# A change to a kernel

A Trainium2 kernel in raw Bass. Each change is traced through the code before it is run; then its result is given, and at the end why.

## The inputs

From the reference program:

~~~python
D_MODEL = 1024
BATCH = 1
SEQ = 1024
DEPTH = 2
N_META = 16
D_MIX = 1024
FOURIER_HEADS = 4
FOURIER_HEAD_DIM = 64
D_FOURIER = FOURIER_HEADS * FOURIER_HEAD_DIM
POOL_WINDOWS = (2, 4, 8, 16)
N_POOL_GROUPS = 4
POOL_GROUP_DIM = 64
D_POOL = N_POOL_GROUPS * POOL_GROUP_DIM
MLA_HEADS = 4
QK_NOPE_DIM = 128
QK_ROPE_DIM = 64
V_HEAD_DIM = 128
D_ATTN = MLA_HEADS * V_HEAD_DIM
Q_LORA_RANK = 384
KV_LORA_RANK = 256
ROPE_THETA = 10000.0
QUERY_BLOCK = 128
NORM_EPS = 1e-6
IN_SIZES = (D_FOURIER, D_FOURIER, D_POOL, D_POOL, Q_LORA_RANK, KV_LORA_RANK, QK_ROPE_DIM, D_ATTN)
D_IN = 2 * D_FOURIER + 2 * D_POOL + Q_LORA_RANK + KV_LORA_RANK + QK_ROPE_DIM + D_ATTN
DEPTH_2 = 1
PLE_DIM = 256
N_BRANCHES = 4
BRANCH_WIDTH = D_MODEL // 4
HEAD_DIM = 64
N_HEADS = BRANCH_WIDTH // HEAD_DIM
S5_GROUP_CH = 16
S5_GROUPS = BRANCH_WIDTH // S5_GROUP_CH
S5_STATE = 64
RWKV_DECAY_LORA = 64
RWKV_AAA_LORA = 64
RWKV_GATE_LORA = 128
D_FF = 4 * D_MODEL
QBLOCK = 128
LN_EPS = 1e-5
def setup_inputs(seed=0):
    out = dict(first_inputs(seed))
    for name, value in second_inputs(seed + 1).items():
        if name != "x":
            out[name + "_2"] = value
    return out
def setup_inputs(seed=0):
    import zlib
    import numpy as np
    out = dict(_drawn_inputs(seed))
    spreads = {}
    factors = {'q_norm_w': 3.501, 'kv_norm_w': 2.747}
    for name, (base, spread) in spreads.items():
        noise = np.random.default_rng([zlib.crc32(name.encode()), seed]).standard_normal(out[name].shape)
        drawn = base * np.exp(spread * noise) if base else spread * noise
        out[name] = __import__('jax').numpy.asarray(drawn.astype(out[name].dtype))
    for name, factor in factors.items():
        out[name] = (out[name] * factor).astype(out[name].dtype)
    return out
~~~

## The kernel

This version passes the check below. Parts that the changes do not touch are left out, as marked.

~~~python
from contextlib import ExitStack, contextmanager
from functools import partial
import math
import numpy as np
import concourse.bass as bass
from concourse import mybir
F32 = mybir.dt.float32
I32 = mybir.dt.int32
FR = mybir.dt.float32r
ACT = mybir.ActivationFunctionType
ALU = mybir.AluOpType
AX = mybir.AxisListType.X
# ... lines 13 to 38 left out
class Core:
    def __init__(self, nc, ctx):
        self.nc = nc
        self.ctx = self.whole = ctx
        self.psum = ctx.enter_context(nc.psum_tensor("psum", [P, 8, 512], F32))
        self.named = {}
        self.phases, self.spent, self.opened = 0, (ExitStack(), []), None
        self.tensors = 0
    def sb(self, name, shape, dt=F32, align=64):
        self.tensors += 1
        over = -(-(-self.nc.sbuf_base // 32) * 32) % align
        if over:
            self.ctx.enter_context(self.nc.sbuf_tensor(f"fill_{self.tensors}", [P, over // 4], F32))
        return self.ctx.enter_context(self.nc.sbuf_tensor(f"{name}_{self.tensors}", shape, dt))
    def pair(self, name, shape):
        align = 2048 if shape[-1] == T2 else 64
        hi, lo = self.sb(name + "_hi", shape, FR, align), self.sb(name + "_lo", shape, FR, align)
        return (lambda k: hi[:, k, :]), (lambda k: lo[:, k, :])
    def place(self, name, shape, at, dt=F32):
        base = -(-self.nc.sbuf_base // 32) * 32
        with self.scope():
            if at > base:
                self.tensors += 1
                self.ctx.enter_context(self.nc.sbuf_tensor(f"fill_{self.tensors}", [P, (at - base) // 4], F32))
# ... lines 63 to 97 left out
class Slots:
    def __init__(self, kept, early):
        self.kept, self.early = kept, early
    def __getitem__(self, key):
        rows, m, cols = key
# ... lines 103 to 105 left out
class Mix:
    def __init__(self, rows, last):
        self.rows, self.last = rows, last
# ... lines 109 to 111 left out
class Weights:
    def __init__(self, core, tiles):
        self.core, self.tiles, self.taken = core, tiles, 0
        split = 2 * KT * P * 4
        self.sums = core.place("w_sum", [P, 2, KT, P], -(-core.nc.sbuf_base // 512) * 512 + 2 * split)
        self.raw = core.sb("w_raw", [P, 2, KT, P], align=512)
        self.hi = core.sb("w_hi", [P, 2, KT, P], FR, 512)
        self.lo = core.sb("w_lo", [P, 2, KT, P], FR, 512)
        self.loaded = [core.sem("w_loaded0"), core.sem("w_loaded1")]
        self.hi_done, self.split_done = core.sem("w_hi_done"), core.sem("w_split_done")
        self.tile_done = core.sem("tile_done")
        self.acc_free = [core.sem("acc_free0"), core.sem("acc_free1")]
# ... lines 124 to 126 left out
    def load(self, sp, g):
        if g < len(self.tiles):
            if g >= 2:
                sp.wait_ge(self.split_done, g - 1)
            sp.dma_start(self.raw[:, g % 2], self.tiles[g]).then_inc(self.loaded[g % 2], 16)
# ... lines 132 to 143 left out
    def product(self, g, k, acc, hi, lo, nch, ch, kt=KT):
        nc = self.core.nc
        for part, (w, x) in enumerate(((self.hi, hi), (self.hi, lo), (self.lo, hi))):
# ... lines 147 to 157 left out
        part = FirstTile(core, g0, acc[g0 % 2], hi, lo, nch, ch, src, x_hi, x_lo)
# ... lines 159 to 212 left out
class FirstTile:
    def __init__(self, core, g, acc, hi, lo, nch, ch, src, x_hi, x_lo):
        self.core, self.g, self.acc, self.hi, self.lo, self.nch, self.ch = core, g, acc, hi, lo, nch, ch
        self.src, self.x_hi, self.x_lo = src, x_hi, x_lo
        self.done = 0
        all_but_last = slice(0, (nch - 1) * ch)
        self.pieces = [(k, slice(0, nch * ch)) for k in range(KT - 1)]
        self.pieces += [(KT - 1, all_but_last), (KT - 1, slice((nch - 1) * ch, nch * ch))]
# ... lines 221 to 242 left out
class ScaledProducts:
    AHEAD = 4
    def __init__(self, core, n, hi, lo, src, scale, nch, ch, r, r_cols, rows, sq, follows):
        self.core, self.n, self.hi, self.lo, self.src, self.scale = core, n, hi, lo, src, scale
        self.nch, self.ch, self.r, self.r_cols = nch, ch, r, r_cols
        self.rows, self.sq = rows, sq
        self.ahead = self.AHEAD if follows else 0
        self.squares = [KT - 1] if follows else list(range(KT))
        self.sums_at = 3 if follows else KT - 1
# ... lines 252 to 257 left out
    def sync(self, sp, up_to=None, first=0):
# ... lines 259 to 300 left out
        self.core.nc.vector.scalar_tensor_tensor(out=self.lo(k), in0=self.src(k), scalar=self.scale(k),
                                                 in1=self.hi(k).bitcast(F32), op0=ALU.mult, op1=ALU.subtract) \
# ... lines 303 to 338 left out
    def vector_tile(self, dve, m, dst, scale=1.0):
# ... lines 340 to 361 left out
        rows = InputRows(core, core.nc.vector, slots, more, row_step, sems[-2:])
# ... lines 363 to 483 left out
class PairedProducts:
    A11, A12, S2, S1, S3, S4, A22 = range(7)
    BANKS = (7, 2, 5, 3, 4, 0, 1, 6)
    U, X, V, W = range(4)
# ... lines 488 to 491 left out
    def __init__(self, core, io, hi, lo):
        self.core, self.io, self.hi, self.lo, self.w = core, io, hi, lo, core.weights
        self.quarters = core.place("pair_rows", [P, 6, CH2], 31680)
        self.other = core.place("pair_w", [P, 2, KT, P], S5Inputs.FIN_AT)
        self.temps = core.place("pair_w_sums", [P, 2, KT // 2, P], 188416)
        t_at = 57344
        self.t_hi = core.place("t_hi", [P, 4, KT // 2, CH2], t_at, FR)
        self.t_lo = core.place("t_lo", [P, 4, KT // 2, CH2], t_at + 16 * KT // 2 * CH2, FR)
        self.t_raw = core.place("t_raw", [P, 4, KT // 2, CH2], t_at + 16 * KT // 2 * CH2)
        self.n = len(PAIRS2)
        self.slots, self.before, last = [], [], {}
        for x in range(7 * self.n):
            s = (x + 2) % 4 if x < 7 * self.n // 2 else (x + 2 - 7 * self.n) % 4
            self.slots.append(s)
            self.before.append(last.get(s))
            last[s] = x
    def begin(self, rows, scale, r, wait_plain, semaphores):
        self.rows, self.scale, self.r, self.wait_plain = rows, scale, r, wait_plain
# ... lines 510 to 539 left out
    def load(self, sp, p):
        for n in range(2):
            sp.dma_start(self.raw(p)[:, n], w_tile(self.io, "w_branches_in")(PAIRS2[p][n])) \
                .then_inc(self.pw_in[p % 2], 16)
    def loaded(self, eng, p):
        eng.wait_ge(self.pw_in[p % 2], 32 * (p // 2 + 1))
    def store(self, sp, p, i, step):
        m = PAIRS2[p][0 if i in (self.X, self.V) else 1]
        cols = slice(0, CH2) if i in (self.X, self.U) else slice(CH2, T2)
        sp.wait_ge(self.step, self.STEPS * p + step)
        sp.dma_start(self.io["proj2"][m][:, cols], self.quarter(p, i)).then_inc(self.stored[(4 * p + i) % 6], 16)
    def all_stored(self, eng):
        uses = 4 * self.n
        for n in range(6):
            eng.wait_ge(self.stored[n], 16 * ((uses - n + 5) // 6))
# ... lines 555 to 565 left out
    def scalar_weight(self, act, x):
        p, j = divmod(x, 7)
        if j in (self.S1, self.S3, self.S2, self.S4):
            act.wait_ge(self.w_sums, 4 * p + (self.S1, self.S3, self.S2, self.S4).index(j) + 1)
        else:
            self.loaded(act, p)
        if self.before[x] is not None:
            act.wait_ge(self.done, self.before[x] + 1)
        self.core.nc.scalar.activation(self.ring(self.w.hi, x), self.source(x), ACT.Copy).then_inc(self.w_hi_done, 1)
    def scalar_copy(self, act, p):
        act.wait_ge(self.done, 7 * p + 1)
# ... lines 577 to 579 left out
    def pool_weight(self, pool, x):
        pool.wait_ge(self.w_hi_done, x + 1)
        self.core.nc.gpsimd.tensor_tensor(self.ring(self.w.lo, x), self.source(x),
                                          self.ring(self.w.hi, x).bitcast(F32), ALU.subtract) \
            .then_inc(self.w_lo_done, 1)
    def bank(self, p, j):
        return self.BANKS[(7 * p + j) % 8]
    def tensor_pair(self, pe, p):
        nc = self.core.nc
        for j in range(7):
            x = 7 * p + j
            pe.wait_ge(self.w_lo_done, x + 1)
# ... lines 592 to 599 left out
            for kk in range(KT // 2):
# ... lines 601 to 603 left out
                if p == 0 and j in (self.S1, self.S3, self.S2, self.A22):
                    pe.wait_ge(self.t_lo_done, 4 * kk + (self.S1, self.S3, self.S2, self.A22).index(j) + 1)
# ... lines 606 to 608 left out
            last.then_inc(self.done, 1)
# ... lines 610 to 627 left out
    def vector_weights(self, dve, p):
        nc, raw, half = self.core.nc, self.raw(p), KT // 2
        if p:
            dve.wait_ge(self.w_lo_done, 7 * (p - 1) + self.S1 + 1)
# ... lines 632 to 638 left out
    def vector_last_weight(self, dve, p):
        raw, half = self.raw(p), KT // 2
        dve.wait_ge(self.w_lo_done, 7 * p + self.A12 + 1)
# ... lines 642 to 644 left out
    def vector_add(self, dve, p, j, dst, src):
        dve.wait_ge(self.done, 7 * p + j + 1)
        self.core.nc.vector.tensor_tensor(self.quarter(p, dst), self.core.psum[:, self.bank(p, j), :],
                                          self.quarter(p, src), ALU.add).then_inc(self.step, 1)
    def vector_scale(self, dve, p, i):
        m = PAIRS2[p][0 if i in (self.X, self.V) else 1]
        cols = slice(META, META + CH2) if i in (self.X, self.U) else slice(META + CH2, META + T2)
        scale = ATT_SCALE if m in range(P_ATT, P_FORGET, 3) else 1.0
        self.core.nc.vector.scalar_tensor_tensor(out=self.quarter(p, i), in0=self.quarter(p, i), scalar=scale, in1=self.r[:, cols],
                                                 op0=ALU.mult, op1=ALU.mult).then_inc(self.step, 1)
    def vector_first(self, dve, p):
        before = self.STEPS * p
# ... lines 657 to 666 left out
        before = self.STEPS * p
# ... lines 668 to 679 left out
def branch_products(core, io, hi, lo, stage, sq, h_all, vecs, r, ones, pairs, s5, coming, comes_first):
# ... lines 681 to 687 left out
    with core.phase(*x.SEMAPHORES, "stored0", "stored1", "h_normed", "h_stored", "next_in", *PairedProducts.SEMAPHORES,
                    *s5.SEMAPHORES) as (block, *sems):
        stored0, stored1, h_normed, h_stored, next_in = sems[n:n + 5]
        n_pair = n + 5 + len(PairedProducts.SEMAPHORES)
        pairs.begin(row, lambda k: vecs[:, k:k + 1], r, lambda eng, n: x.wait_read_out(eng, plain - n), sems[n + 5:n_pair])
        s5.begin(sems[n_pair:])
        ready = comes_first(x, *sems[:n])
        stored = [stored0, stored1]
        g0 = x.g0
        def keep_row(sp, k):
            sp.wait_ge(h_normed, k + 1)
            sp.dma_start(io["h_kept"][k], row(k)).then_inc(h_stored, 16)
        @block.sync
        def _(sp):
# ... lines 702 to 706 left out
            pairs.load(sp, 1)
            sp.wait_ge(w.split_done, g0 + plain)
            pairs.load(sp, 0)
            sp.wait_ge(h_normed, 1)
            s5.sync_parameters(sp, io)
# ... lines 712 to 727 stand in the diff
            sp.wait_ge(next_in, 16 * len(coming))
        @block.gpsimd
        def _(pool):
            for g in range(g0 + 1, g0 + plain):
                w.split(pool, g)
            for n in range(7 * pairs.n):
                pairs.pool_weight(pool, n)
# ... lines 735 to 742 stand in the diff
                x.tensor_tile(pe, m, ones)
            for p in range(pairs.n):
                pairs.tensor_pair(pe, p)
        @block.scalar
        def _(act):
            def store(m):
                x.wait_read_out(act, m)
                act.dma_start(io["proj2"][PLAIN2[m]], stage[:, m % 2, :]).then_inc(stored[m % 2], 16)
            x.scalar_start(act, ready)
            pairs.scalar_rows(act, x.x_lo)
            store(0)
            pairs.scalar_sums(act, 0)
            store(1)
            pairs.scalar_sums(act, 1)
            pairs.scalar_sums(act, 2)
            store(2)
            pairs.scalar_sums(act, 3)
            act.wait_ge(w.tile_done, g0 + plain - 1)
            pairs.scalar_weight(act, 0)
            pairs.scalar_weight(act, 1)
            store(3)
# ... lines 764 to 769 stand in the diff
            for p in range(pairs.n):
# ... lines 771 to 781 stand in the diff
            def tile(m):
                if m >= 2:
                    dve.wait_ge(stored[m % 2], 16 * (m // 2))
# ... lines 785 to 789 left out
            s5.vector(dve)
            def norm_row(k):
                nc.vector.tensor_tensor(row(k), row(k), r[:, META:META + T2], ALU.mult).then_inc(h_normed, 1)
# ... lines 793 to 800 left out
            norm_row(0)
            tile(3)
            norm_row(1)
            norm_row(2)
            tile(4)
            norm_row(3)
            for p in range(pairs.n):
                pairs.vector_last_weight(dve, p)
                if p + 1 == pairs.n:
                    dve.wait_ge(pairs.w_lo_done, 7 * p + pairs.S1 + 1)
                    s5.vector_in(dve, 0)
                pairs.vector_first(dve, p)
                if p + 1 < pairs.n:
# ... lines 814 to 838 stand in the diff
        self.pairs, self.stored_rows, self.h_stored = pairs, stored_rows, h_stored
    def stored(self, eng):
        for b in range(2):
            eng.wait_ge(self.stored_rows[b], 16 * ((len(PLAIN2) + 1 - b) // 2))
        self.pairs.all_stored(eng)
    def h_kept(self, eng):
        eng.wait_ge(self.h_stored, 16 * KT)
    def multiplied(self, eng):
        eng.wait_ge(self.pairs.done, 7 * self.pairs.n)
    def read_out(self, eng):
        eng.wait_ge(self.pairs.step, self.pairs.STEPS * self.pairs.n)
class GateTiles:
    def __init__(self, core, io, hi, lo, r, stage):
        self.core, self.io, self.hi, self.lo, self.r, self.stage = core, io, hi, lo, r, stage
        self.g0 = core.weights.take(N_GATES)
        self.piece = self.half_read = self.half_stored = self.split_next = 0
        self.two = False
        self.first_done, self.first_read = core.sem("gate_first_done"), core.sem("gate_first_read")
        self.stored = [core.sem("gate_stored0"), core.sem("gate_stored1")]
# ... lines 858 to 881 left out
    def vector(self, dve):
# ... lines 883 to 889 left out
        if x >= 2:
            dve.wait_ge(self.stored[c], 16 * t)
# ... lines 892 to 895 left out
    def sync(self, sp, tiles):
        w = self.core.weights
        for t in range(self.half_stored // 2, self.half_stored // 2 + tiles):
# ... lines 899 to 901 left out
            sp.dma_start(self.io["gates_kept"][t, :, 0:CH2], self.stage[:, 0, :]).then_inc(self.stored[0], 16)
            sp.wait_ge(w.acc_free[g % 2], g // 2 + 1)
            sp.dma_start(self.io["gates_kept"][t, :, CH2:], self.stage[:, 1, :]).then_inc(self.stored[1], 16)
# ... lines 905 to 909 left out
def load_rows(core, io, h, ident, ones, vecs, x, *semaphores):
    w = core.weights
    x.begin(semaphores)
    with core.phase(*[f"h_in{k}" for k in range(KT)], "vecs_in", "ident_in") as (block, *sems):
# ... lines 914 to 919 left out
        def _(sp):
# ... lines 921 to 925 left out
            sp.dma_start(ident[:], io["ident"]).then_inc(ident_in, 16)
# ... lines 927 to 1091 left out
class InputRows:
    PAD = 8
    def __init__(self, core, dve, slots, more, row_step, counts_in):
        self.core, self.dve, self.slots, self.row_step, self.counts_in = core, dve, slots, row_step, counts_in
        wide = flat(slots.early[:, CKV:, :])
        width = L1 + 2 * self.PAD
        self.sums = wide[:, 0:width], wide[:, width:2 * width]
        self.counts = wide[:, 2 * width:2 * width + L1], more[:, HALF:HALF + L1]
        self.half = more[:, 0:L1 - HALF]
        self.done = 0
# ... lines 1102 to 1111 left out
        lo, hi = self.PAD - reach, self.PAD + L1 + reach
# ... lines 1113 to 1129 left out
        for rows, win in ((slice(0, 64), b), (slice(64, P), a)):
# ... lines 1131 to 1141 left out
class HeadTensors:
    def __init__(self, core):
        kn0 = core.sb("kn_hi", [P, TP], FR, 32), core.sb("kn_lo", [P, TP], FR, 32)
        kn1 = core.sb("kn_hi", [P, TP], FR, 32), core.sb("kn_lo", [P, TP], FR, 32)
        self.kn_hi, self.kn_lo = (kn0[0], kn1[0]), (kn0[1], kn1[1])
        self.pT_hi, self.pT_lo = (core.sb(name, [HT, NH, CH1], FR) for name in ("pT_hi", "pT_lo"))
        self.v_hi, self.v_lo = core.sb("v_hi", [HT, NH, P], FR), core.sb("v_lo", [HT, NH, P], FR)
        self.qn_hi, self.qn_lo, self.qr_both = (core.sb(name, [P, 2, CH1], FR, 32)
                                                for name in ("qn_hi", "qn_lo", "qr_both"))
        self.small = core.sb("softmax_small", [P, 4, 2], align=32)
        self.prob = [core.sb("prob", [HT, TP], align=32) for b in range(2)]
        self.qa, self.qb = (core.sb(name, [64, CH1], align=32) for name in ("rope_cos", "rope_sin"))
        self.kr_hi, self.kr_lo = core.sb("kr_hi", [P, TP], FR, 32), core.sb("kr_lo", [P, TP], FR, 32)
def latent_heads(core, io, layer, slots, mix, rope, wqk, ident, tensors, first_tile):
# ... lines 1156 to 1179 left out
    with core.phase("pads_set", "wqk_in2", "wqk_in3", "job_done", "job_hi", "job_saved", "qr_step",
# ... lines 1181 to 1262 left out
        def _(act):
            for s in steps:
# ... lines 1265 to 1271 left out
                for job in head_jobs(s):
# ... lines 1273 to 1283 left out
                    if kind == "v":
                        nc.scalar.activation(v_hi[:, v_tiles(c), :], v_bank(j, c), ACT.Copy).then_inc(job_hi, 1)
# ... lines 1286 to 1296 left out
                if 1 <= s <= tiles:
# ... lines 1298 to 1301 left out
                    nc.scalar.activation(pT_hi[:, :, x % 3 * HT:(x % 3 + 1) * HT].rearrange("p (b t) n -> p b t n", b=3),
                                         turned, ACT.Copy).then_inc(turned_hi, 1)
# ... lines 1304 to 1363 left out
def shape_tables():
# ... lines 1365 to 1382 left out
    return {k_: np.ascontiguousarray(v.astype(f32)) for k_, v in dict(
        rope=rope, dft_head=dft_head, dft_time=dft_time, inv_count=inv_count,
        ident=np.eye(P)).items()}
# ... lines 1386 to 1404 left out
        rows = slice(64 * (g % 2), 64 * (g % 2) + 64)
# ... lines 1406 to 1419 left out
ATT_SCALE = 64 ** -0.5
# ... lines 1421 to 1430 left out
NCH = T2 // SC
# ... lines 1432 to 1434 left out
KSPAD = NCH // 2
def chain(eng, sem):
    done = [0]
    def link(ins):
        done[0] += 1
        ins.then_inc(sem, 1)
        eng.wait_ge(sem, done[0])
# ... lines 1442 to 1444 left out
def second_block(core, io, h_all, h_life, ones, ident, final_w, r, comes_first):
    nc = core.nc
    with core.scope():
        vecs = core.sb("vecs2", [P, int(V_END)])
        right = ExitStack()
# ... lines 1450 to 1456 stand in the diff
                stage, last_sq = core.sb("stage", [P, 2, T2]), core.sb("last_square", [P, TP])
                ended = branch_products(core, io, hi, lo, stage, last_sq[:], h_all, final_w, r, ones, pairs, s5,
                                        [(vecs[:], io["vec2"])], comes_first)
            h_life.close()
            ybr = right.enter_context(nc.sbuf_tensor("branches", [P, KT, T2], F32, side="right"))
# ... lines 1462 to 1464 left out
            with core.scope():
                s5_branch(core, io, gates, masks, vecs, ybr, s5, ended, ident, [(masks[:], io["masks"])])
# ... lines 1467 to 1472 left out
        output_and_mlp(core, io, gates, ybr, r, vecs, ones, ident)
class GatedBranches:
    def __init__(self, core, io, gates, ybr, y_hi, y_lo, ring, tmp, rows, hi, lo, x_lo):
        self.core, self.io, self.gates, self.ybr, self.y_hi, self.y_lo = core, io, gates, ybr, y_hi, y_lo
        self.ring, self.tmp, self.rows, self.hi, self.lo, self.x_lo = ring, tmp, rows, hi, lo, x_lo
        self.g0 = core.weights.take(KT)
# ... lines 1479 to 1489 left out
    def make(self):
        core, nc, w, io = self.core, self.core.nc, self.core.weights, self.io
        ybr, y_hi, y_lo, ring, tmp, rows = self.ybr, self.y_hi, self.y_lo, self.ring, self.tmp, self.rows
        with core.phase("gate_in0", "gate_in1", "gate_in2", "gate_in3", "y_hi", "y_lo", "values_done", "opened",
# ... lines 1494 to 1498 left out
            def _(sp):
                for m in range(N_GATES):
                    for b in range(2):
                        sp.wait_ge(self.gates.stored[b], 16 * (m + 1))
# ... lines 1503 to 1529 left out
            def _(act):
                def split(k):
                    nc.scalar.activation(y_hi[:, k, :], ybr[:, k, :], ACT.Copy).then_inc(y_hi_done, 1)
                def high(j, n=3, cols=slice(0, T2)):
                    act.wait_ge(added, 3 * j + n)
                    nc.scalar.activation(self.hi(j)[:, cols], rows(j)[:, cols], ACT.Copy).then_inc(merged_hi, 1)
# ... lines 1536 to 1548 left out
            def _(dve):
# ... lines 1550 to 1557 left out
                for b in range(2):
                    dve.wait_ge(self.gates.stored[b], 16 * N_GATES)
# ... lines 1560 to 1591 left out
def w_tile(io, name, first=0):
    def get(m):
        return io[name][bass.ds(m + first, 1)].rearrange("a p k n -> (a p) k n")
# ... lines 1595 to 2132 left out
def rwkv_chunks(core, gates, masks, raw, xs, mids, state, ybr, rows_kept):
# ... lines 2134 to 2172 left out
    with core.phase("c_zeroed", "c_diff", "c_exp", "c_scaled", "c_padded", "c_T", "c_Tsaved", "c_gram", "c_gsaved",
# ... lines 2174 to 2225 left out
        def _(dve):
            link = chain(dve, dve_step)
            def scale(h, i):
# ... lines 2229 to 2250 left out
            for c in range(-1, count + 1):
                f = c + 1
                X, XT = inv[:, f % 2, 0], inv[:, f % 2, 1]
                for n in range(1, LEVELS):
# ... lines 2255 to 2280 left out
                    if f < count and n == 3:
                        nc.vector.tensor_tensor(X, four(M_IDENT), X, ALU.subtract).then_inc(first_ready, 1)
# ... lines 2283 to 2314 left out
        def _(pe):
            def grams(c, i):
                pads = padded[:, (0, 0, 1, 0, 1)[i]]
# ... lines 2318 to 2401 left out
            for c in range(-1, count + 1):
                X, XT = inv[:, c % 2, 0], inv[:, c % 2, 1]
                f = c + 1
                for n in range(1, LEVELS):
                    if 0 <= c < count:
                        pe.wait_ge(level_ready, 6 * c + n)
                        for g in range(2):
# ... lines 2409 to 2412 left out
                            for e in range(2):
                                hd = 2 * g + e
                                last = nc.tensor.matmul(psum[:, g, e * P:(e + 1) * P], level(n)[:, hd, :],
                                                        X[:, hd, :], start=True, stop=True)
# ... lines 2417 to 2434 left out
                    if f < count and n <= 3:
                        start(f, n - 1)
                    if f < count and 4 <= n <= 5:
# ... lines 2438 to 2445 stand in the diff
        self.pw = self.home("s5_powers", [P, 2, SC + 1, 8])
        self.aw = self.home("s5_shift_powers", [P, 3, 7, 8])
        self.bb = self.home("s5_bbar", [P, 3, 8, S5_CH])
        self.at = self.SHORT_AT
        self.par = self.home("s5_par", [P, 3, 8])
        self.bc = self.home("s5_bc", [P, 4, 8, S5_CH])
        self.tmp = self.home("s5_tmp", [P, 16, 8])
        self.rnd = self.home("s5_round", [P, 8], I32)
        self.products = self.home("s5_products", [P, 2, 4 * 8])
        self.at = self.LATE_AT
        self.u = self.home("s5_u", [P, 2, T2])
        self.ug = self.home("s5_ug", [P, S5_G, NCH])
        self.kt = self.home("s5_scan_tmp", [P, 2, 2, T2])
        self.hout = self.home("s5_out", [P, 2, S5_G, (SC + 1) * S5_CH])
        self.glu = self.home("s5_glu", [P, 2, 2, P])
        self.scratch = core.place("s5_in_products", [P, 2, CH2], 188416)
    def home(self, name, shape, dt=F32):
        at = self.at
        self.at += -(-4 * math.prod(shape[1:]) // 64) * 64
        return self.core.place(name, shape, at, dt)
    SEMAPHORES = ("s5_dve", "s5_exp", "s5_ang", "s5_sin", "s5_par_in", "s5_bc_in", "s5_u_in",
                  "s5_out_made", "s5_out_cleared")
    def begin(self, semaphores):
        (self.stepped, self.exp_ready, self.ang_ready, self.sin_ready, self.par_in, self.bc_in,
         self.u_in, self.out_made, self.out_cleared) = semaphores
# ... lines 2471 to 2473 left out
    def load_rows(self, act, io):
        for m in range(2):
            act.dma_start(self.u[:, m, :], io["proj2"][P_S5 + m]).then_inc(self.u_in, 16)
            for i in range(SC):
                act.dma_start(self.ug[S5_CH * i:S5_CH * (i + 1), 8 * m:8 * m + 8, :],
                             io["proj2"][P_S5 + m].rearrange("(g c) (i n) -> i c g n", g=8, i=SC)[i]) \
# ... lines 2480 to 2485 stand in the diff
    def scalar_angle(self, act):
        nc, tmp = self.core.nc, self.tmp
        act.wait_ge(self.ang_ready, 1)
        nc.scalar.activation(tmp[:, 1, :], tmp[:, 1, :], ACT.Exp).then_inc(self.exp_ready, 1)
        nc.scalar.activation(tmp[:, 4, :], tmp[:, 2, :], ACT.Sin).then_inc(self.sin_ready, 1)
        nc.scalar.activation(tmp[:, 5, :], tmp[:, 2, :], ACT.Sin, scale=0.5).then_inc(self.sin_ready, 1)
# ... lines 2492 to 2509 left out
    def vector_angle(self, dve):
        nc, tt, ts, link, rnd = self.core.nc, self.tt, self.ts, self.link, self.rnd
        lre, lim = self.par[:, 0, :], self.par[:, 1, :]
        dt, mag, ang, turns, t1 = (self.tmp[:, i, :] for i in (0, 1, 2, 3, 10))
        PI = 3.1415925
        dve.wait_ge(self.exp_ready, 1)
        tt(mag, lre, dt, ALU.mult)
        tt(ang, lim, dt, ALU.mult)
        ts(turns, ang, 1.0 / (2 * np.pi), None, ALU.mult)
        link(nc.vector.tensor_copy(rnd[:], turns))
        link(nc.vector.tensor_copy(turns, rnd[:]))
        for part in (6.28125, 0.0019350051879882812, 3.0199159819999247e-07):
            ts(t1, turns, part, None, ALU.mult)
            tt(ang, ang, t1, ALU.subtract)
        link(nc.vector.tensor_scalar(ang, ang, PI, -PI, ALU.min, ALU.max))
        nc.vector.tensor_copy(t1, ang).then_inc(self.ang_ready, 1)
    def vector_coefficients(self, dve, part):
        nc, tt, ts, link, pw, bb, bc = self.core.nc, self.tt, self.ts, self.link, self.pw, self.bb, self.bc
        lre, lim = self.par[:, 0, :], self.par[:, 1, :]
        (_, mag, _, _, sn, sh, den, nr, fre, fim, t1, t2, _, rdn, _, _) = (self.tmp[:, i, :] for i in range(16))
        lbr, lbi = pw[:, 0, 1, :], pw[:, 1, 1, :]
        if part == 0:
            dve.wait_ge(self.sin_ready, 2)
            dve.wait_ge(self.exp_ready, 2)
            tt(t1, sh, sh, ALU.mult)
            ts(t1, t1, -2.0, 1.0, ALU.mult, ALU.add)
            tt(lbr, mag, t1, ALU.mult)
            tt(lbi, mag, sn, ALU.mult)
            tt(t1, lre, lre, ALU.mult)
            tt(t2, lim, lim, ALU.mult)
            tt(den, t1, t2, ALU.add)
            link(nc.vector.reciprocal(rdn, den))
            ts(nr, lbr, 1.0, None, ALU.subtract)
        if part == 1:
            tt(t1, nr, lre, ALU.mult)
            tt(t2, lbi, lim, ALU.mult)
            tt(t1, t1, t2, ALU.add)
            tt(fre, t1, rdn, ALU.mult)
            tt(t1, lbi, lre, ALU.mult)
            tt(t2, nr, lim, ALU.mult)
            tt(t1, t1, t2, ALU.subtract)
            tt(fim, t1, rdn, ALU.mult)
        def wide(ap):
            return ap.unsqueeze(2).broadcast_to([P, 8, S5_CH])
        if part == 2:
            dve.wait_ge(self.bc_in, 16)
            tt(bb[:, 0], wide(fre), bc[:, 0], ALU.mult)
            tt(bb[:, 2], wide(fim), bc[:, 1], ALU.mult)
            tt(bb[:, 0], bb[:, 0], bb[:, 2], ALU.subtract)
            tt(bb[:, 1], wide(fre), bc[:, 1], ALU.mult)
            tt(bb[:, 2], wide(fim), bc[:, 0], ALU.mult)
            tt(bb[:, 1], bb[:, 1], bb[:, 2], ALU.add)
    def vector_powers(self, dve, n):
# ... lines 2563 to 2566 left out
        some, last = slice(1, n + 1), [pw[:, q, n, :].unsqueeze(1).broadcast_to([P, n, 8]) for q in range(2)]
# ... lines 2568 to 2571 left out
    def vector_shift_powers(self, dve, which):
        nc, link, pw, aw = self.core.nc, self.link, self.pw, self.aw
        t1, t2 = self.tmp[:, 10, :], self.tmp[:, 11, :]
        if which[0] == 1:
            link(nc.vector.tensor_copy(aw[:, 0:2, 0, :], pw[:, :, SC, :]))
        for n in which:
            p = self.cmul(None, aw[:, 1, n, :], aw[:, 0, n - 1, :], aw[:, 1, n - 1, :], aw[:, 0, n - 1, :],
                          aw[:, 1, n - 1, :], t1, t2)
            link(nc.vector.tensor_copy(aw[:, 0, n, :], p))
# ... lines 2581 to 2587 stand in the diff
    def vector_out(self, dve, n0, n1, part):
        nc, tt, link, pw, bc, kt, hout = self.core.nc, self.tt, self.link, self.pw, self.bc, self.kt, self.hout
        w = n1 - n0
        def powers(q):
            return pw[:, q, n0:n1, :].rearrange("p n t -> p t n").unsqueeze(3).broadcast_to([P, 8, w, S5_CH])
        def coeff(i):
            return bc[:, i].unsqueeze(2).broadcast_to([P, 8, w, S5_CH])
# ... lines 2595 to 2598 left out
        for e in range(2):
            rows = slice(64 * e, 64 * e + 64)
            dst = hout[rows, part].rearrange("p (t e) n -> p t e n", e=2)[:, :, e, n0 * S5_CH:n1 * S5_CH]
# ... lines 2602 to 2622 left out
def s5_branch(core, io, gates, masks, vecs, ybr, inputs, ended, ident, coming):
# ... lines 2624 to 2626 left out
    toe = core.sb("s5_toeplitz", [P, S5_G, P])
# ... lines 2628 to 2630 left out
    ks = [ybr[:, 2 + 3 * n:5 + 3 * n, :].rearrange("p a t -> p (a t)")
          .rearrange("p (q t n) -> p q t n", q=2, t=8) for n in range(2)]
    gates.two = True
    (g_saved, l_saved, dve_step, toe_in, rest_in) = s5_states(core, io, gates, ident, x, finT, toe, ks, ended,
                                                               [(glu[:], io["s5_glu_w"])] + coming)
    ug, hout = x.ug, x.hout
# ... lines 2637 to 2642 left out
    with core.phase("yg_done", "yg_saved", "y_out0", "y_out1", "y_in0", "y_in1", "ys_saved", "gelu_ready", "glu_done", "glu_ready",
# ... lines 2644 to 2666 left out
        def _(pe):
            pe.wait_ge(g_saved, 4)
            pe.wait_ge(l_saved, 4)
            pe.wait_ge(toe_in, 16 * SC)
            pe.wait_ge(dve_step, 2 * 16 * SHIFTS)
# ... lines 2672 to 2681 left out
            pe.wait_ge(rest_in, 32)
# ... lines 2683 to 2690 left out
        def _(act):
            for q in range(4):
                act.wait_ge(yg_done, q + 1)
                nc.scalar.activation(yg[:, 4 * q:4 * q + 4, :].rearrange("p g n -> p (g n)"), core.psum[:, q, :],
                                     ACT.Copy).then_inc(yg_saved, 1)
# ... lines 2696 to 2715 left out
            for _half in range(3):
                gates.vector(dve)
def s5_states(core, io, gates, ident, x, finT, toe, ks, ended, coming):
    nc = core.nc
# ... lines 2720 to 2727 stand in the diff
        def _(sp):
            ended.stored(sp)
            ended.h_kept(sp)
            gates.sync(sp, 1)
# ... lines 2732 to 2738 stand in the diff
                             toe_row[:, :, 0:P - S5_CH * i]).then_inc(toe_in, 16)
# ... lines 2740 to 2750 stand in the diff
            gates.tensor(pe, 2 * KT)
            ended.read_out(pe)
            for q in range(4):
                if q >= 2:
                    pe.wait_ge(fT_saved, q - 1)
                for n in range(4):
                    last = nc.tensor.transpose(core.psum[:, 2 + q % 2, n * P:(n + 1) * P],
                                               fin[:, q // 2, 4 * (q % 2) + n, :], ident[:])
                last.then_inc(fT, 1)
            x.wait_rows(pe)
            for part in range(2):
                pe.wait_ge(fT_saved, 2 * part + 2)
                for t in range(8):
                    for e in range(2):
                        last = nc.tensor.matmul(
                            core.psum[64 * e:64 * e + 64, 2 * part + t // 4, (t % 4) * P:(t % 4 + 1) * P],
# ... lines 2767 to 2772 stand in the diff
                for g in range(4 * q, 4 * q + 4):
                    dst = core.psum[0:S5_CH, g_bank(q), (g % 4) * P:(g % 4 + 1) * P]
                    nc.tensor.matmul(dst, bb[:, 0, g // 2, :], hout[:, 0, g, 0:P], start=True, stop=False)
                    last = nc.tensor.matmul(dst, bb[:, 1, g // 2, :], hout[:, 1, g, 0:P], start=False, stop=True)
                last.then_inc(g_done, 1)
# ... lines 2778 to 2783 stand in the diff
                                     core.psum[:, 2 + q % 2, :], ACT.Copy).then_inc(fT_saved, 1)
            for part in range(2):
                act.wait_ge(l_done, part + 1)
                for a in range(2):
# ... lines 2788 to 2793 stand in the diff
                                     core.psum[0:S5_CH, g_bank(q), :], ACT.Copy).then_inc(g_saved, 1)
        @block.vector
        def _(dve):
            done = [0]
            def shifted(dst, part, x, factor, add, t):
                if done[0] >= 16:
                    dve.wait_ge(dve_step, done[0] - 15)
                nc.vector.scalar_tensor_tensor(out=dst[:, part, t, KSPAD:], in0=x, scalar=factor[:, t:t + 1], in1=add,
                                               op0=ALU.mult, op1=ALU.add).then_inc(dve_step, 1)
                done[0] += 1
                if done[0] > 20 and done[0] % 12 == 8:
                    gates.vector(dve)
            x.vector_outs(dve)
# ... lines 2807 to 2813 stand in the diff
                back = slice(KSPAD - d, KSPAD + NCH - d)
                for part in range(2):
                    for t in range(8):
                        shifted(dst, part, src[:, 0, t, back], aw[:, part, n], src[:, part, t, KSPAD:], t)
                for part in range(2):
                    for t in range(8):
                        shifted(dst, part, src[:, 1, t, back], aw[:, 2 - 2 * part, n], dst[:, part, t, KSPAD:], t)
            gates.vector(dve)
    return g_saved, l_saved, dve_step, toe_in, rest_in
def output_and_mlp(core, io, gates, ybr, r, vecs, ones, ident):
# ... lines 2824 to 2870 left out
def output_halves(core, io, block, branches, h_tiles, h_in, hi, lo, merged_lo, kept, norms, mlp):
# ... lines 2872 to 2874 left out
    with core.phase("other_done", "other_free", "swept", "swept_free") as (block, other_done, other_free, swept, swept_free):
# ... lines 2876 to 2886 left out
        def _(sp):
            w.load(sp, g0 + 2)
            sp.wait_ge(w.tile_done, branches.g0 + KT)
            for k in range(KT):
                sp.dma_start(h_tiles[:, k, :], io["h_kept"][k]).then_inc(h_in[2 * k // KT], 16)
# ... lines 2892 to 3074 left out
class HalfNorm:
# ... lines 3076 to 3079 left out
    def __init__(self, core, half, tiles, rows, small, bank, g, b, out, ones, ident, semaphores):
        self.core, self.half, self.tiles, self.sm, self.bank = core, half, tiles, small, bank
        self.heads, self.rows, self.squares = rows
        self.g, self.b, self.out, self.ones, self.ident = g, b, out, ones, ident
        (self.early, self.c_summed, self.c_ready, self.shifted, self.late_shifted, self.squared, self.late, self.sq_added,
         self.summed, self.small, self.root, self.diag, self.spread, self.scaled, self.subtracted, self.ready, *rest) = semaphores
        if out is not None:
            self.sq_late, self.copied, self.subtracted_pool, self.stored = rest
# ... lines 3088 to 3100 left out
    def center(self, act, tiles=KT // 2, bank=None):
        act.wait_ge(self.c_summed, 1)
        bank = self.bank if bank is None else bank
        self.core.nc.scalar.activation(self.row(self.CENTER), self.core.psum[:, bank:bank + 1, :], ACT.Copy,
                                       scale=1.0 / (tiles * P)).then_inc(self.c_ready, 1)
# ... lines 3106 to 3181 left out
        self.core.nc.scalar.activation(self.x(k), self.x(k), ACT.Identity, bias=self.b(k), scale=self.g(k)) \
            .then_inc(self.ready, 1)
    def store(self, sp, order):
        for n, k in enumerate(order):
            sp.wait_ge(self.ready, n + 1)
            cols = slice(self.half * CH2, (self.half + 1) * CH2)
            sp.dma_start(self.out[:, k, cols], self.tiles[:, k, cols]).then_inc(self.stored, 16)
class BlockMlp:
# ... lines 3190 to 3198 left out
    def __init__(self, core, io, x, x_hi, x_lo, hidden, total, r, values, firsts, norms, semaphores):
        self.core, self.io, self.x, self.x_hi, self.x_lo, self.hidden = core, io, x, x_hi, x_lo, hidden
# ... lines 3201 to 3223 left out
        self.ended = {double[4]: e for e, double in enumerate(self.doubles) if double[4] is not None}
        act_ops = {0: (2, 1, 1, 0, 0, 0, 0), 1: (0,) * 7}
        dve_ops = {0: (0, 1, 1, 2, 1, 2, 1), 1: (2, 2, 2, 2, 1, 2, 1)}
        self.act_ops, self.dve_ops, self.banks, self.before, latest = [0], [0], [], [], {4: None, 0: None, 2: None}
# ... lines 3228 to 3273 left out
    def load(self, sp, j):
        io, w = self.io, self.core.weights
# ... lines 3276 to 3319 left out
        return self.slot(self.core.weights.sums, j) if self.where(j)[2] in self.SUMS else self.raw[j % 3][:, 0:4]
# ... lines 3321 to 3348 left out
    def wait_term(self, eng, n, u, block):
# ... lines 3350 to 3352 left out
        if i >= 7:
            done = 2 * ((i - 7) % 2) + u + 1
# ... lines 3355 to 3370 left out
    def part_sum(self, dve, n, u):
        q = self.product_of(n)
        if self.SIGNS[q]:
            for block in self.TERMS[q]:
                self.wait_term(dve, n, u, block)
            done = self.pieces(n) - 2 + u
# ... lines 3377 to 3427 left out
        hi, lo = self.quarter(self.x_hi, n), self.quarter(self.x_lo, n)
# ... lines 3429 to 3449 left out
    def keep(self, act, e, below, c, scale=1.0):
        self.double_done(act, e)
        self.core.nc.scalar.activation(self.first_part(e, below, c), self.bank_pair(e), ACT.Copy, scale=scale) \
# ... lines 3453 to 3456 left out
        part = self.first_part(e, below, c)
# ... lines 3458 to 3460 left out
        part = self.total_part(e, below, c)
# ... lines 3462 to 3479 left out
        nc, core, w = self.core.nc, self.core, self.core.weights
        before, after = self.firsts
# ... lines 3482 to 3916 left out
def build(nc, io):
    with ExitStack() as ctx:
        core = Core(nc, ctx)
        h_life = ExitStack()
        h = h_life.enter_context(nc.sbuf_tensor("h", [P, KT, TP], F32, side="right"))
        ident = core.sb("ident", [P, P])
# ... lines 3923 to 3929 left out
        core.weights = Weights(core, tiles)
        with core.scope():
            second_block(core, io, h, h_life, ones, ident, *first_block(core, io, h, ident, ones))
def kernel(**inputs):
# ... lines 3934 to 3943 left out
    io = {k[3:]: nc.dram_tensor(k, v.shape, F32, kind="ExternalInput").ap() for k, v in arrays.items()}
# ... lines 3945 to 3947 left out
    io["h_kept"] = nc.dram_tensor("h_kept", (KT, P, T2), F32, kind="Internal").ap()
# ... lines 3949 to 3955 left out
~~~

## The check

Each version is built for the chip and then run in the instruction-level simulator with its race detector on. The run must end, and the outputs must be finite and agree with the reference within bounds. A version can fail by a data race, a semaphore race, a deadlock, NaN or inf, wrong values, a read of memory that it has not written, or a refusal by the build. The simulator fills memory that was never written with NaN and refuses most reads of bytes that still belong to an earlier tile. The race detector takes semaphore waits and drains, with what follows from them, as order. Queue order serves between TensorE's matmuls and transposes, except in the row-tile case below; on another engine it does not order a compute instruction's write after an earlier compute instruction's read, whatever the distance. It also counts as data races, when nothing orders them, two engines on one PSUM bank and 32-partition quadrant, reads included; two matmuls from different row tiles of one tiling mode into one bank and quadrant; and two Pool instructions in which different Q7 cores both read or both write the same 16 partitions, the cores being counted from each operand's start partition. A wait on an engine's compute instruction covers its earlier compute instructions. Most reads of SBUF or PSUM bytes last written under another tensor's name are refused, padding included.

## Change 1, to the kernel above

~~~diff
--- before.py
+++ after.py
@@ -712,16 +712,16 @@
             for k in range(4):
                 keep_row(sp, k)
             for p in range(pairs.n):
-                pairs.store(sp, p, pairs.X, 3)
-                sp.wait_ge(pairs.w_lo_done, 7 * (p + 1))
-                if p + 2 < pairs.n:
-                    pairs.load(sp, p + 2)
                 if p == pairs.n - 1:
+                    sp.wait_ge(pairs.w_lo_done, 7 * (p + 1))
                     w.load(sp, g0 + plain)
                     w.load(sp, g0 + plain + 1)
-                if p in (1, 3):
-                    keep_row(sp, p + 3)
-                    keep_row(sp, p + 4)
+                pairs.store(sp, p, pairs.X, 3)
+                if p + 2 < pairs.n:
+                    sp.wait_ge(pairs.w_lo_done, 7 * (p + 1))
+                    pairs.load(sp, p + 2)
+                for k in {2: (4, 5), 5: (6,), 6: (7,)}.get(p, ()):
+                    keep_row(sp, k)
                 pairs.store(sp, p, pairs.W, 7)
                 pairs.store(sp, p, pairs.V, 9)
                 pairs.store(sp, p, pairs.U, 11)
@@ -735,8 +735,6 @@
             pool.wait_ge(pairs.done, max(n for n in range(7 * pairs.n)
                                          if pairs.slots[n] // 2 == (g0 + plain) % 2) + 1)
             w.split(pool, g0 + plain)
-            pool.wait_ge(pairs.done, 7 * (pairs.n - 1) + pairs.S3 + 1)
-            nc.gpsimd.memset(s5.hout[:], 0.0).then_inc(s5.out_cleared, 1)
         @block.tensor
         def _(pe):
             for m in range(plain):
@@ -764,6 +762,7 @@
             act.wait_ge(w.tile_done, g0 + plain)
             pairs.scalar_weight(act, 2)
             pairs.scalar_weight(act, 3)
+            s5.scalar_step(act)
             store(4)
             for b in range(2):
                 act.wait_ge(stored[b], 16 * ((plain + 1 - b) // 2))
@@ -771,11 +770,10 @@
                 pairs.scalar_copy(act, p)
                 for n in range(7 * p + 4, min(7 * p + 11, 7 * pairs.n)):
                     pairs.scalar_weight(act, n)
-                if p == 0:
-                    s5.scalar_step(act)
-                if p == 2:
+                if p == 1:
                     s5.scalar_angle(act)
             act.wait_ge(pairs.done, 7 * (pairs.n - 1) + pairs.S3 + 1)
+            s5.scalar_clear(act)
             s5.load_rows(act, io)
         @block.vector
         def _(dve):
@@ -814,25 +812,29 @@
                     pairs.vector_weights(dve, p + 1)
                 else:
                     s5.vector_in(dve, 1)
-                    s5.vector_shift_powers(dve, (5, 6))
                 pairs.vector_second(dve, p)
-                if p in (0, 2):
-                    norm_row(p + 4)
-                    norm_row(p + 5)
+                if p == 0:
+                    s5.vector_angle(dve)
                 if p == 1:
-                    s5.vector_angle(dve)
+                    norm_row(4)
+                    norm_row(5)
+                if p == 2:
+                    s5.vector_coefficients(dve, 0)
+                    s5.vector_coefficients(dve, 1)
                 if p == 3:
-                    s5.vector_coefficients(dve, 0)
-                if p == 4:
-                    s5.vector_coefficients(dve, 1)
-                if p == 5:
                     s5.vector_coefficients(dve, 2)
                     s5.vector_powers(dve, 1)
-                if p == 6:
+                if p == 4:
                     s5.vector_powers(dve, 2)
                     s5.vector_powers(dve, 4)
+                    norm_row(6)
+                if p == 5:
+                    s5.vector_shift_powers(dve, (1, 2))
+                    norm_row(7)
+                if p == 6:
+                    s5.vector_shift_powers(dve, (3, 4))
                 if p == 7:
-                    s5.vector_shift_powers(dve, (1, 2, 3, 4))
+                    s5.vector_shift_powers(dve, (5, 6))
     return BranchesEnded(pairs, stored, h_stored)
 class BranchesEnded:
     def __init__(self, pairs, stored_rows, h_stored):
@@ -1450,7 +1452,7 @@
         with core.scope():
             h_at = 122880
             hi, lo = (rows_of(core.place("h2", [P, KT, T2], h_at + n * 4 * KT * T2, FR)) for n in range(2))
-            pairs, s5 = PairedProducts(core, io, hi, lo), S5Inputs(core)
+            pairs, s5 = PairedProducts(core, io, hi, lo), S5Inputs(core, ident)
             together = ExitStack()
             together.enter_context(core.phase())
             with core.scope():
@@ -2438,8 +2440,8 @@
                         start(f, 2 * n - 4)
 class S5Inputs:
     FIN_AT, SMALL_AT, LATE_AT, SHORT_AT = 44032, 52224, 57344, 192512
-    def __init__(self, core):
-        self.core = core
+    def __init__(self, core, ident):
+        self.core, self.ident = core, ident
         self.at = self.FIN_AT
         self.fin = self.home("s5_in", [P, 2, 8, P])
         assert self.at == self.SMALL_AT
@@ -2480,6 +2482,13 @@
                     .then_inc(self.u_in, 16)
     def wait_rows(self, eng):
         eng.wait_ge(self.u_in, 16 * 2 * (SC + 1))
+    def scalar_clear(self, act):
+        for e in range(2):
+            rows = slice(64 * e, 64 * e + 64)
+            for part in range(2):
+                out = self.hout[rows, part].rearrange("p (t e) n -> p t e n", e=2)[:, :, 1 - e, :]
+                self.core.nc.scalar.activation(out, self.ident[rows, 0:1].unsqueeze(2).broadcast_to(out.shape), ACT.Copy,
+                                               scale=0.0).then_inc(self.out_cleared, 1)
     def scalar_step(self, act):
         act.wait_ge(self.par_in, 16)
         self.core.nc.scalar.activation(self.tmp[:, 0, :], self.par[:, 2, :], ACT.Exp).then_inc(self.exp_ready, 1)
@@ -2581,7 +2590,6 @@
         if which[-1] == 6:
             link(nc.vector.tensor_scalar(aw[:, 2], aw[:, 1], -1.0, None, ALU.mult))
     def vector_outs(self, dve):
-        dve.wait_ge(self.out_cleared, 1)
         for n0, n1 in ((0, SC), (SC, SC + 1)):
             for part in range(2):
                 self.vector_out(dve, n0, n1, part)
@@ -2720,8 +2728,8 @@
     fin, ug, bb, hout, kt, aw = x.fin, x.ug, x.bb, x.hout, x.kt, x.aw
     toe_row = kt.rearrange("p a b n -> p (a b n)")[0:S5_CH, 0:S5_G * P].rearrange("p (g n) -> p g n", g=S5_G)
     with core.phase("f_T", "f_Tsaved", "g_done", "g_saved", "toe_in", "l_done", "l_saved", "k_dve", "rest_in",
-                    "cleared") as \
-            (block, fT, fT_saved, g_done, g_saved, toe_in, l_done, l_saved, dve_step, rest_in, cleared):
+                    "cleared", "toe_cleared") as \
+            (block, fT, fT_saved, g_done, g_saved, toe_in, l_done, l_saved, dve_step, rest_in, cleared, toe_cleared):
         def g_bank(q):
             return (4, 5, 0, 1)[q]
         @block.sync
@@ -2732,7 +2740,7 @@
             sp.wait_ge(x.out_made, 1)
             for dst, source in coming:
                 sp.dma_start(dst, source).then_inc(rest_in, 16)
-            sp.wait_ge(cleared, 1)
+            sp.wait_ge(toe_cleared, 1)
             sp.wait_ge(g_saved, 4)
             for i in range(SC):
                 sp.dma_start(toe[S5_CH * i:S5_CH * (i + 1), :, S5_CH * i:P],
@@ -2740,11 +2748,6 @@
             gates.sync(sp, 9)
         @block.gpsimd
         def _(pool):
-            ended.stored(pool)
-            ended.h_kept(pool)
-            nc.gpsimd.memset(toe[:], 0.0).then_inc(cleared, 1)
-            for n in range(2):
-                nc.gpsimd.memset(ks[n][:, :, :, 0:KSPAD], 0.0).then_inc(cleared, 1)
             gates.gpsimd(pool, 10)
         @block.tensor
         def _(pe):
@@ -2767,6 +2770,7 @@
                             finT[:, part, t, 64 * e:64 * e + 64], ug[:, 2 * t + e, :], start=True, stop=True)
                 last.then_inc(l_done, 1)
             pe.wait_ge(x.out_made, 1)
+            pe.wait_ge(x.out_cleared, 4)
             for q in range(4):
                 if q == 2:
                     pe.wait_ge(l_saved, 2)
@@ -2778,6 +2782,12 @@
             gates.tensor(pe, 18 * KT)
         @block.scalar
         def _(act):
+            ended.stored(act)
+            ended.h_kept(act)
+            for n in range(2):
+                pads = ks[n][:, :, :, 0:KSPAD].rearrange("p q t n -> p (q t) n")
+                nc.scalar.activation(pads, ident[:, 0:1].unsqueeze(2).broadcast_to(pads.shape), ACT.Copy, scale=0.0) \
+                    .then_inc(cleared, 1)
             for q in range(4):
                 act.wait_ge(fT, q + 1)
                 nc.scalar.activation(finT[:, q // 2, 4 * (q % 2):4 * (q % 2) + 4, :].rearrange("p t n -> p (t n)"),
@@ -2788,6 +2798,8 @@
                     nc.scalar.activation(ks[0][:, part, :, KSPAD:].rearrange("p (a t) n -> p a t n", a=2)[:, a],
                                          core.psum[:, 2 * part + a, :].rearrange("p (t n) -> p t n", t=4), ACT.Copy) \
                         .then_inc(l_saved, 1)
+            nc.scalar.activation(toe[:], ident[:, 0:1].unsqueeze(2).broadcast_to(toe.shape), ACT.Copy, scale=0.0) \
+                .then_inc(toe_cleared, 1)
             for q in range(4):
                 act.wait_ge(g_done, q + 1)
                 nc.scalar.activation(toe_row[:, 4 * q:4 * q + 4, :].rearrange("p g n -> p (g n)"),
@@ -2807,7 +2819,7 @@
             ended.stored(dve)
             for _half in range(2):
                 gates.vector(dve)
-            dve.wait_ge(cleared, 3)
+            dve.wait_ge(cleared, 2)
             dve.wait_ge(l_saved, 4)
             for n in range(SHIFTS):
                 src, dst, d = ks[n % 2], ks[1 - n % 2], 1 << n
~~~

### Trace

1. Hunks in order.
 - SP pair loop: the last pair waits `w_lo_done` before storing X; other pairs wait only when `p + 2 < pairs.n`; `keep_row` moves to p = 2, 5, 6.
 - Pool: the wait on `done` and the memset of `s5.hout` go.
 - ACT: `scalar_step` moves before `store(4)`, `scalar_angle` to p = 1, and `scalar_clear` is new.
 - DVE: S5 steps and `norm_row` 4 to 7 are rescheduled.
 - `S5Inputs` takes `ident`; `scalar_clear` zeroes half of `hout`, with 4 increments of `out_cleared`.
 - `vector_outs` loses its wait on `out_cleared`; PE gains `out_cleared` 4.
 - `s5_states`: `toe_cleared` is new; Pool loses `ended.stored`, `ended.h_kept` and its memsets; ACT clears the pads and `toe`; the DVE wait falls from 3 to 2.

2. How many pairs? The old code ran shift powers (5, 6) in the last pair and (1, 2, 3, 4) at p = 7. Each power needs the one before it, so the last p is above 7 and n is at least 9. With n = 9 there are 63 products.

3. Can SP block? At p = 8 it waits for `w_lo_done` 63 before storing X. Weight 62 has slot (62+2-63)%4 = 1, last used by x = 58, so ACT waits for done 59, which is S2 of pair 8. The DVE supplies S4 in `vector_last_weight`, ahead of `vector_first`. Quarters 32 to 35 reuse 26 to 29, which are stores of pairs 6 and 7, already issued. There is no cycle through X. At p = 7 nothing is loaded, so the dropped wait protects no transfer there.

4. Do `keep_row` waits match? The DVE norms 4 and 5 at p = 1, 6 at p = 4, 7 at p = 5; SP keeps them at p = 2, 5, 6 with `wait_ge(h_normed, k + 1)`. Order 0 to 7 is kept, each norm one pair ahead. Closed.

5. S5 chain. `scalar_step` waits for `par_in`, which SP starts after `h_normed` 1. `norm_row(0)` precedes `tile(3)`, and ACT has already passed `store(3)`, so that wait can be met. `vector_angle` (DVE p = 0) precedes `scalar_angle` (ACT p = 1), which precedes coefficients 0 (DVE p = 2), which waits for `sin_ready` 2 and `exp_ready` 2. Powers 1, 2, 4 reach index 8 by p = 4; shift powers 1 to 6 follow at p = 5, 6, 7, in rising order. Is `tmp`, at 192512 plus par and bc, still other data when `scalar_step` writes it? `stage` and `last_square` together take 8192+4176 = 12368 bytes, but their addresses are not printed. The pair sums end at 188416+4096 = 192512, so they do not touch it.

6. `hout`. From 57344: u 8192, ug 8192, kt 16384, so `hout` is 90112 to 108544, over `t_lo` indices 0 to 2. If those follow the order S1, S3, S2, A22, their last product is S3; ACT waits `pairs.done ... S3 + 1` before `scalar_clear`, as Pool did. The DVE, without its wait, has still waited for all the products of the last pair through `vector_add` waits on `done`. ACT writes `1 - e`, the DVE writes `e`: disjoint bytes covering all columns. PE waits for `out_made` 1 and `out_cleared` 4 (2 × 2 activations). Closed by `pe.wait_ge(x.out_cleared, 4)`.

7. New operands. `ident[rows, 0:1].unsqueeze(2)` is [64,1,1], broadcast to [64,8,144]; input and output start at the same partition. Identity values are finite, and Copy with scale 0.0 is `func(scale * in + bias)`, hence 0. The pads view merges q stride 1536 with t stride 192, which is 8 × 192, so it is a legal view. Legal.

8. `toe` and pads. ACT waits for both `ended` conditions before its first write. SP waits for `toe_cleared` 1, then issues the DMAs into `toe`; the DVE waits for `cleared` 2, one per `ks`. The new ACT waits depend on SP stores that need nothing later from ACT. Closed.

9. What else did Pool's removed waits order? The next Pool work is `gates.gpsimd(pool, 10)`, which splits gate tiles into `w.hi` and `w.lo`, the memory that the pair ring uses. `ended.stored(pool)` waited for every pair store; SP stores U after step 11, so all 63 products were finished. That order is now gone.

10. Which buffer is next? ACT waits `tile_done, g0 + plain - 1` before weight 0, whose slot is 2, buffer 1. With plain = 5, tile g0+3 therefore sits in buffer 1, and g0+5 = g0+plain is odd too. The last four slots, for x = 59 to 62, are 2, 3, 0, 1. So the Pool wait before `w.split(pool, g0 + plain)` is max x = 60, plus 1: done 61. It frees buffer 1 while S4 (x = 61, slot 0) and A22 (x = 62, slot 1) may still be reading buffer 0.

11. What holds the split of g0+plain+1 into buffer 0? Its raw tile is loaded at p = 8 after `w_lo_done` 63, which says the low parts are written, not that products 61 and 62 have read them. A wait for tile g-2 would mean tile g0+4, finished before the pairs began. `ended.multiplied` would give done 63, but no printed engine calls it here. Is there a phase barrier? `ended.read_out(pe)` and the `together` phase suggest none. The bodies of `split` and `gates.gpsimd` are left out, so a wait inside them cannot be excluded.

12. Was the removed `pool.wait_ge(pairs.done, 7 * (pairs.n - 1) + pairs.S3 + 1)` protective? It equals 56+4+1 = 61, the same value as the kept wait, so it was redundant. The loss is `ended.stored(pool)` alone. The engines synchronize only through semaphores, as the Trainium skill's big-picture page states, so PE reading ring slots 0 and 1 and Pool rewriting them would be unordered.

13. Weighing: S5 order, `hout`, `toe` and the pads close. The Pool split of the second gate tile against the last two pair products has no printed order left. The forecast is a data race on `w.hi`/`w.lo` buffer 0, with a pass remaining possible if the unseen split code waits for the products.

Verdict before the run: it fails with a data race (chance of passing: 36 in 100).

### Result

The version failed with a data race.

~~~text
RaceCondition: Single-core race (core 0)
WRITE(w_hi_6) without proper synchronization with prior op READ(w_hi_6) which is PE instruction #7595, but this WRITE is only synchronized with PE instructions through #7593.
Prior Instruction I-11710 :  PE Matmult out=[dt.float32@psum_set:[[4096, 128], [1, 512]]] in=[dt.float32r@h2_84_set+4608:[[8192, 128], [1, 512]], dt.float32r@w_hi_6_set:[[2048, 128], [1, 128]]] start_tensor_calc=False stop_tensor_calc=False tile_size=(128, 128) tile_position=(0, 0) 
Current Instruction I-12822 :  PL TensorCopy wait:S[tile_done]>=57 out=[dt.float32r@w_hi_6_set:[[2048, 128], [1, 1024]]] in=[dt.float32@w_raw_5_set:[[2048, 128], [1, 1024]]]  update:S[w_hi_done]++1
~~~

## Trying a fix

Steps 9 to 11 found this. The printed Pool copy into `w_hi_6`, offset 0, waits only for `tile_done` 57; PE instruction 7595 still reads there, and PE order ends at 7593. Pool needs all seven products of every pair finished before the gate splits.

~~~diff
--- before.py
+++ after.py
@@ -2749,4 +2749,5 @@
         @block.gpsimd
         def _(pool):
+            ended.multiplied(pool)
             gates.gpsimd(pool, 10)
         @block.tensor
~~~

`ended.multiplied(pool)` waits for `done` 63 with n = 9, so products 61 and 62 finish reading both ring buffers before the gate splits. Pool has already issued every pair weight, so PE needs nothing later from it to reach done 63 and no cycle appears. The semaphore should still be live, as `pairs.step` is for `ended.read_out(pe)`. The remaining risk is a second fault hidden by this race, chiefly in the earlier S5 steps or the new clears. Chance of passing: 80 in 100.

The patched version passed the check.

The run confirms that `ended.multiplied(pool)` suffices and that its semaphore is live; the patched version was not run on a chip. It cures the fault and keeps the change. "waits only" describes that copy; its queue had also passed done 61. "both ring buffers" fits `w.hi` and `w.lo`, in half 0. The first gate split, `w.split(pool, g0 + plain)`, comes before the new wait on Pool's queue, so it may still overlap products 61 and 62; only the later gate splits are held. The same wait placed right after it would serve too.

## Why change 1 failed

A buffer half may be rewritten once its last read is ordered before the write, by a wait that covers that read directly or through other engines. `ended.stored(pool)` did that indirectly before the change, since U is stored after the last product; the lines of the vector steps that put step 11 after that product are left out.

The big-picture page of the Trainium skill states that engines synchronize only through semaphores and that unsynced access to the same memory is a real hazard. A chip could multiply by overwritten weights; how often is not run.

The trace in hindsight. The forecast was right, and steps 9 to 11 decided it; their account of the removed wait and of the second gate split holds. Step 10's parity fits the message: `tile_done` 57 goes with tile 58 in half 0. Step 11 left open whether `split`, `gates.gpsimd` or a phase barrier held the write; the failing run shows that none did. Step 13 named `w.lo` too; the message shows `w_hi_6`, and the repair covers both. The `t_lo` order assumed in step 6 is not named by the message; the patched version passed with `scalar_clear` unchanged.

To carry over. When work is moved off an engine and its waits go with it, list every later read and write on that engine's queue, and on queues that wait for it, and check that the remaining waits, directly or through other engines, still order each one after the earlier conflicting accesses to its bytes.
